# A change to a kernel

A Trainium2 kernel in raw Bass. Each change is traced through the code before it is run; then its result is given, and at the end why.

## The inputs

From the reference program:

~~~python
D_MODEL = 1024
BATCH = 1
SEQ = 256
DEPTH = 1
HEAD_DIM = 64
DIFF_WIDTH = D_MODEL // 2
DIFF_V_DIM = 2 * HEAD_DIM
N_DIFF_HEADS = DIFF_WIDTH // DIFF_V_DIM
MOBA_WIDTH = D_MODEL - DIFF_WIDTH
N_MOBA_HEADS = MOBA_WIDTH // HEAD_DIM
MIX_WIDTH = DIFF_WIDTH + MOBA_WIDTH
DQ_COLS = N_DIFF_HEADS * 2 * HEAD_DIM
DK_COLS = N_DIFF_HEADS * 2 * HEAD_DIM
DV_COLS = N_DIFF_HEADS * DIFF_V_DIM
MQ_COLS = N_MOBA_HEADS * HEAD_DIM
MK_COLS = N_MOBA_HEADS * HEAD_DIM
MV_COLS = N_MOBA_HEADS * HEAD_DIM
IN_WIDTH = DQ_COLS + DK_COLS + DV_COLS + MQ_COLS + MK_COLS + MV_COLS
Q_BLOCK = 128
MOBA_Q_BLOCK = 64
MOBA_BLOCK = 256
MOBA_TOPK = 3
N_BUCKETS = 32
MAX_DISTANCE = 128
N_BIAS_HEADS = N_DIFF_HEADS + N_MOBA_HEADS
N_GROUPS = 4
EXPERTS_PER_GROUP = 8
N_EXPERTS = N_GROUPS * EXPERTS_PER_GROUP
EXPERT_TOPK = 2
EXPERT_FF = D_MODEL // 2
EPS = 1e-6
NEG = -1e30
kernel_name = "hymba_diff_moba_hmoe_block"
_drawn_inputs = setup_inputs
def setup_inputs(seed: int = 0) -> dict:
    key = jax.random.key(seed)
    ks = jax.random.split(key, 24)
    f32 = jnp.float32
    nrm = lambda k, shape, s: jax.random.normal(k, shape, f32) * s
    gain = lambda k, shape: 1.0 + 0.05 * jax.random.normal(k, shape, f32)
    d = D_MODEL
    return {
        "x": nrm(ks[0], (BATCH, SEQ, d), 1.0),
        "c": nrm(ks[1], (BATCH, d), 1.0),
        "w_ada": nrm(ks[2], (DEPTH, d, 6 * d), 0.5 * d ** -0.5),
        "b_ada": nrm(ks[3], (DEPTH, 6 * d), 0.01),
        "pre_mix_gain": gain(ks[4], (DEPTH, d)),
        "post_mix_gain": gain(ks[5], (DEPTH, d)),
        "pre_ffn_gain": gain(ks[6], (DEPTH, d)),
        "post_ffn_gain": gain(ks[7], (DEPTH, d)),
        "w_in": nrm(ks[8], (DEPTH, d, IN_WIDTH), d ** -0.5),
        "lambda_q1": nrm(ks[9], (DEPTH, HEAD_DIM), 0.1),
        "lambda_k1": nrm(ks[10], (DEPTH, HEAD_DIM), 0.1),
        "lambda_q2": nrm(ks[11], (DEPTH, HEAD_DIM), 0.1),
        "lambda_k2": nrm(ks[12], (DEPTH, HEAD_DIM), 0.1),
        "diff_head_gain": gain(ks[13], (DEPTH, DIFF_V_DIM)),
        "w_out": nrm(ks[14], (DEPTH, MIX_WIDTH, d), MIX_WIDTH ** -0.5),
        "rel_bias": nrm(ks[15], (N_BUCKETS, N_BIAS_HEADS), 0.5),
        "w_group": nrm(ks[16], (DEPTH, d, N_GROUPS), d ** -0.5),
        "b_group": nrm(ks[17], (DEPTH, N_GROUPS), 0.01),
        "w_expert": nrm(ks[18], (DEPTH, d, N_EXPERTS), d ** -0.5),
        "b_expert": nrm(ks[19], (DEPTH, N_EXPERTS), 0.01),
        "w_gate": nrm(ks[20], (DEPTH, N_EXPERTS, d, EXPERT_FF), d ** -0.5),
        "w_up": nrm(ks[21], (DEPTH, N_EXPERTS, d, EXPERT_FF), d ** -0.5),
        "w_down": nrm(ks[22], (DEPTH, N_EXPERTS, EXPERT_FF, d), EXPERT_FF ** -0.5),
    }
def setup_inputs(seed=0):
    import zlib
    import numpy as np
    out = dict(_drawn_inputs(seed))
    spreads = {}
    factors = {'post_ffn_gain': 4.15,
     'lambda_q1': 8.0,
     'lambda_k1': 2.767,
     'b_group': 3.262,
     'b_expert': 2.959}
    for name, (base, spread) in spreads.items():
        noise = np.random.default_rng([zlib.crc32(name.encode()), seed]).standard_normal(out[name].shape)
        drawn = base * np.exp(spread * noise) if base else spread * noise
        out[name] = jnp.asarray(drawn.astype(out[name].dtype))
    for name, factor in factors.items():
        out[name] = (out[name] * factor).astype(out[name].dtype)
    return out
~~~

## The kernel

This version passes the check below. Parts that the changes do not touch are left out, as marked.

~~~python
import math
from contextlib import ExitStack
import concourse.bass as bass
from concourse import mybir
P = 128
SEQ, D = 256, 1024
TT = SEQ // P
DC = D // P
HEAD = 64
N_DIFF, N_MOBA = 4, 8
N_BIAS = N_DIFF + N_MOBA
PAIRS = N_DIFF + N_MOBA // 2
# ... lines 13 to 15 left out
FF = D // 2
FC = FF // P
# ... lines 18 to 31 left out
def prologue_units():
    halves = [[("first", part, 2 * half + j) for part in (1, 0) for j in range(2)]
# ... lines 34 to 64 left out
def build(nc, x, c, w_ada, b_ada, pre_mix_gain, post_mix_gain, pre_ffn_gain, post_ffn_gain, w_in,
# ... lines 66 to 70 left out
    with ctx:
        def sb(name, shape, dt=f32, at=ctx):
            return at.enter_context(nc.sbuf_tensor(name, shape, dt))
        def sem(name):
            return ctx.enter_context(nc.semaphore(name))
# ... lines 76 to 80 left out
        X = sb("X", [P, TT, D])
        with nc.sbuf_tensor("Hn", [P, TT, D], f32) as h:
            Hn = h
# ... lines 84 to 95 left out
        st = sb("st", [P, 64])
# ... lines 97 to 103 left out
        def gates(part):
            return PG[:, 0:N_EXPERTS, 1 + part, :].rearrange("p e t -> p t e")
# ... lines 106 to 121 left out
        before = gain[:, 0, 0:P]
# ... lines 123 to 133 left out
        GU = sb("GU", [P, 2 * FF])
# ... lines 135 to 140 left out
        OH = sb("OH", [P, 2, TT, 2 * SLOTS], bf16)
        ST = sb("ST", [P, 2, SEQ], f32r)
        gcol = sb("gcol", [P, 2])
        WH += [sb(f"WH{slot}", [P, UW], f32r) for slot in range(EARLY_SPLITS, SPLITS)]
        junk = W[0][:, 0:D]
        PS = ctx.enter_context(nc.psum_tensor("PS", [P, 8, 512], f32))
        OUT = PS[:, 0:4, :].rearrange("p (t n) f -> p t (n f)", t=TT)
        ACC = PS[:, 4:8, :].rearrange("p (t n) f -> p t (n f)", t=TT)
        line_dram = nc.dram_tensor("line_dram", [N_BIAS, 3 * P], f32).ap()
        unit_in = [sem(f"unit_in{s}") for s in range(RING)]
        spare_in = sem("spare_in")
        ada_used, first_used, win_used = sem("ada_used"), sem("first_used"), sem("win_used")
        first_in = {n: sem(f"first_in{n}") for n, unit in enumerate(UNITS) if unit[0] == "first"}
        bank_zero = sem("bank_zero")
        c_mm, gain_mm, gcol_ready, scale_mm, scale_ready, shift_mm, shift_ready, hT_act, hT_dve = (
            sem(n) for n in ("c_mm", "gain_mm", "gcol_ready", "scale_mm", "scale_ready", "shift_mm", "shift_ready", "hT_act", "hT_dve"))
        xT_mm = sem("xT_mm")
        x_in = [sem(f"x_in{t}") for t in range(TT)]
        c_in, ada_b_in, ada_b_rest, pre_gain_in, gain_in, tab_in, lam_in = (
            sem(n) for n in ("c_in", "ada_b_in", "ada_b_rest", "pre_gain_in", "gain_in", "tab_in", "lam_in"))
        router_in, hgain_in, line_out, toe_in = (sem(n) for n in ("router_in", "hgain_in", "line_out", "toe_in"))
        mod_zero, rest_zero, consts, table_set, pool_step = (sem(n) for n in ("mod_zero", "rest_zero", "consts", "table_set", "pool_step"))
        c_silu, mod_mm, mod_row = (sem(n) for n in ("c_silu", "mod_mm", "mod_row"))
        stat_sq, stat_std, stat_inv = sem("stat_sq"), sem("stat_std"), sem("stat_inv")
        h_ready, hT_mm, hT_ready = sem("h_ready"), sem("hT_mm"), sem("hT_ready")
        proj_ready, lam_sum, lam_exp, lam_ready = (sem(n) for n in ("proj_ready", "lam_sum", "lam_exp", "lam_ready"))
        score_mm, score_read, negmax, exp_ready, prob_ready = (sem(n) for n in ("score_mm", "score_read", "negmax", "exp_ready", "prob_ready"))
        pt_mm, pt_ready, pv_mm, y_ready = (sem(n) for n in ("pt_mm", "pt_ready", "pv_mm", "y_ready"))
        sq_mm, rms_ready, inv_rms, diag_ready, rms_mm, ydiff_ready = (
            sem(n) for n in ("sq_mm", "rms_ready", "inv_rms", "diag_ready", "rms_mm", "ydiff_ready"))
# ... lines 171 to 176 stand in the diff
        hi_ready, lo_ready, split_used = sem("hi_ready"), sem("lo_ready"), sem("split_used")
        onehot_ready, prep_mm, gather_mm, scatT_ready, xt_ready = (
            sem(n) for n in ("onehot_ready", "prep_mm", "gather_mm", "scatT_ready", "xt_ready"))
        gu_read, gt_mm, silu_ready, hid_step, hid_ready = (
            sem(n) for n in ("gu_read", "gt_mm", "silu_ready", "hid_step", "hid_ready"))
        zero_ready, xh_ready, part_ready, rest_ready, h3_ready = (
            sem(n) for n in ("zero_ready", "xh_ready", "part_ready", "rest_ready", "h3_ready"))
        yh_ready, yl_ready, scat_mm = sem("yh_ready"), sem("yl_ready"), sem("scat_mm")
        gu_half, down_half, yh_half, yl_half = sem("gu_half"), sem("down_half"), sem("yh_half"), sem("yl_half")
        cur_ready, pass_shift, final_row, stored = sem("cur_ready"), sem("pass_shift"), sem("final_row"), sem("stored")
        final_scaled = sem("final_scaled")
        gained, warm = sem("gained"), sem("warm")
        block = ctx.enter_context(nc.Block())
        def projection_bank(b, half):
            return 4 + half if b == 1 else half
        def value_bank(g):
            return 6 + g % 2 if g < N_DIFF else 6
        def output_chunk(g):
            return g if g < N_DIFF else 4 + g
        ON_TENSOR = (2, 3, 6, 7)
        FIRST_DONE = {(1, 0): 2, (1, 1): 4, (0, 0): 8, (0, 1): 13, (1, 2): 17, (1, 3): 21, (0, 2): 25, (0, 3): 30}
        def by_pairs(eng, pair):
            pair(0)
            with eng.Fori(1, LAST_PAIR) as i:
                pair(i)
            pair(LAST_PAIR)
        def most_tokens(eng):
            eng.wait_ge(placed, 1)
            return eng.value_load(maxcnt[0:1, 0:1], min_val=0, max_val=SEQ)
        def more_passes(eng, most, one_pass, p=1):
# ... lines 207 to 241 left out
        def _(sp):
            def load(n, source):
                k = source.shape[1]
                sp.dma_start(W[slot_of(n)][:].rearrange("p (k f) -> p k f", k=k), source).then_inc(unit_in[slot_of(n)], 16)
            def wait_reader(n):
                kind, a, b = UNITS[n]
                if kind == "first":
                    sp.wait_ge(first_used, FIRST_DONE[a, b])
                    if a == 1:
                        sp.wait_ge(scale_mm, b // 2 + 1)
                elif kind == "ada":
                    sp.wait_ge(ada_used, ADA_ORDER.index(UNITS[n]) + 1)
                elif kind == "win":
                    sp.wait_ge(win_used, 2 * (a + 1))
                else:
                    sp.wait_ge(out_mm, TT)
            for n, (kind, a, b) in enumerate(UNITS):
                if n >= RING:
                    wait_reader(n - RING)
                    sp.wait_ge(unit_in[slot_of(n - IN_FLIGHT)], 16 * uses_of(n - IN_FLIGHT))
                elif n >= AHEAD:
                    sp.wait_ge(unit_in[n - AHEAD], 16)
                if kind == "first":
                    at = a * D + b // 2 * HALF
                    rows = w_ada[0].rearrange("(k p) n -> p k n", p=P)[:, 4 * (b % 2):4 * (b % 2) + 4, at:at + HALF]
                    for pair, landed in ((0, first_in[n]), (1, unit_in[n])):
                        sp.dma_start(W[n][:, 2 * pair * HALF:2 * (pair + 1) * HALF].rearrange("p (k f) -> p k f", k=2),
                                     rows[:, 2 * pair:2 * pair + 2, :]).then_inc(landed, 16)
                elif kind == "ada":
                    load(n, w_ada[0, b * P:(b + 1) * P, a * UW:(a + 1) * UW].rearrange("p (k f) -> p k f", k=1))
                elif kind == "win":
                    load(n, w_in[0].rearrange("(h k p) n -> h p k n", h=2, p=P)[b][:, :, a * 512:(a + 1) * 512])
                else:
                    load(n, w_out[0].rearrange("(h k p) n -> h p k n", h=4, p=P)[a])
            def stream(p):
                first = N_EXPERTS * p * UPE
                for u in range(2 * UPE):
                    if p == 0:
                        wait_reader(BASE + u - RING)
                    else:
                        sp.wait_ge(split_used, first + u + 1 - RING)
                    if p == 0 and u == SPARE:
                        load(BASE + u, unit_source(2 + u // UPE, u % UPE))
                    else:
                        load(BASE + u, unit_source(u // UPE, u % UPE))
                if p == 0:
                    sp.wait_ge(h3_ready, TT)
                    sp.dma_start(Hn[:].rearrange("p t (two f) -> p (t two) f", two=2), unit_source(SPARE // UPE, SPARE % UPE)).then_inc(spare_in, 16)
                    for u in range(2 * UPE):
                        if u != SPARE:
                            sp.wait_ge(split_used, u + 1)
                            load(BASE + u, unit_source(2 + u // UPE, u % UPE))
                with sp.Fori(2 if p == 0 else 1, N_EXPERTS // 2) as i:
                    for u in range(2 * UPE):
                        sp.wait_ge(split_used, i * (2 * UPE) + (first + u + 1 - RING))
                        load(BASE + u, unit_source(i * 2 + u // UPE, u % UPE))
            stream(0)
            more_passes(sp, most_tokens(sp), stream)
# ... lines 300 to 306 stand in the diff
        def _(pool):
            def on_all(row, n):
                return bass.AP(row.tensor, row.offset, [[0, P], [1, n]])
            nc.gpsimd.memset(ones[:], 1.0).then_inc(pool_step, 1)
            nc.gpsimd.memset(epsb[:], EPS).then_inc(consts, 1)
            pool.wait_ge(pool_step, 1)
            nc.gpsimd.affine_select(out=ident[:], in_=ones[:], compare_op=ALU.is_equal, fill=0.0, base=0,
                                    pattern=[[-1, P]], channel_multiplier=1).then_inc(consts, 1)
            nc.gpsimd.affine_select(out=before, in_=ones[:], compare_op=ALU.is_gt, fill=0.0, base=0,
                                    pattern=[[1, P]], channel_multiplier=-1).then_inc(consts, 1)
            nc.gpsimd.iota(slot_no[:], pattern=[[0, 2], [1, SLOTS]], base=0, channel_multiplier=0,
                           allow_small_or_imprecise_dtypes=True).then_inc(consts, 1)
            nc.gpsimd.iota(num32[:], pattern=[[0, TT], [1, N_EXPERTS]], base=-64, channel_multiplier=0,
                           allow_small_or_imprecise_dtypes=True).then_inc(consts, 1)
            nc.gpsimd.memset(S[:, 0, 0, 0:2 * P], 0.0).then_inc(bank_zero, 1)
            nc.gpsimd.memset(MOD[:, 2 * D:], 0.0).then_inc(rest_zero, 1)
            nc.gpsimd.memset(line[:], NEG).then_inc(pool_step, 1)
            pool.wait_ge(pool_step, 2)
            pool.wait_ge(tab_in, 16)
            spread = buckets()
            for lo, hi, b in spread:
                nc.gpsimd.tensor_scalar(line[:, P - 1 + lo:P + hi], ones[0:N_BIAS, 0:1].to_broadcast([N_BIAS, hi - lo + 1]),
                                        tabT[:, b:b + 1], None, ALU.mult).then_inc(table_set, 1)
            pool.wait_ge(table_set, len(spread))
            pool.dma_start(line_dram, line[:]).then_inc(line_out, 16)
            pool.wait_ge(line_out, 16)
            pool.wait_ge(unit_in[slot_of(UNIT_AT["win", 2, 1])], 16 * uses_of(UNIT_AT["win", 2, 1]))
            pool.dma_start(toe[:], bass.AP(line_dram.tensor, 0, [[1, P], [3 * P, N_BIAS], [1, SEQ]])).then_inc(toe_in, 16)
            pool.wait_ge(unit_in[slot_of(UNIT_AT["win", 5, 1])], 16 * uses_of(UNIT_AT["win", 5, 1]))
            with nc.allow_non_contiguous_dma(reason="router columns"):
# ... lines 337 to 345 left out
            nc.gpsimd.tensor_tensor(stack2[:], ident[:, 0:SLOTS], ident[:, SLOTS:P], ALU.add).then_inc(consts, 1)
# ... lines 347 to 353 left out
            nc.gpsimd.tensor_tensor(diag, ident[:].rearrange("p (o q) -> p o q", o=1).to_broadcast([P, n, P]),
                                    st[:, 56:56 + n].rearrange("p (n o) -> p n o", o=1).to_broadcast([P, n, P]),
                                    ALU.mult).then_inc(diag_ready, 1)
            pool.wait_ge(gain_in, 48)
            pool.wait_ge(mod_row, 1)
            nc.gpsimd.tensor_tensor(MOD[:, 2 * D:3 * D], MOD[:, 2 * D:3 * D], gain[:, 1, :], ALU.mult).then_inc(gained, 1)
            pool.wait_ge(mod_row, 3)
            nc.gpsimd.tensor_tensor(MOD[:, 4 * D:5 * D], MOD[:, 4 * D:5 * D], gain[:, 2, :], ALU.mult).then_inc(gained, 1)
            pool.wait_ge(mod_row, 4)
            nc.gpsimd.tensor_tensor(G2[:], G2[:], MOD[:, 5 * D:], ALU.mult).then_inc(gained, 1)
            def column(e, buf):
                nc.gpsimd.tensor_copy(cur[:, buf, :], PG[:, bass.ds(e, 1), 0, :].rearrange("p e t -> p (e t)")).then_inc(cur_ready, 1)
            def prepare(e, buf, m, n):
                pool.wait_ge(cur_ready, m)
                if not isinstance(n, int) or n:
                    pool.wait_ge(onehot_ready, n * (TT + 1))
                column(e + 1, 1 - buf)
                for t in range(TT):
                    nc.gpsimd.tensor_scalar(OH[:, buf, t, :], slot_no[:], cur[:, buf, t:t + 1], None,
                                            ALU.is_equal).then_inc(onehot_ready, 1)
                nc.gpsimd.tensor_copy(cur16[:, buf, :, :], PG[:, bass.ds(e, 1), 1:4, :].rearrange("p e a t -> p (e a) t")).then_inc(onehot_ready, 1)
            def one_pass(p):
                at = (N_EXPERTS + 1) * p
                if p == 0:
                    pool.wait_ge(placed, 1)
                    nc.gpsimd.tensor_copy(cur[:, 1, :], PG[:, 1, 0, :]).then_inc(cur_ready, 2)
                    pool.wait_ge(gates_ready, 1)
                    nc.gpsimd.tensor_copy(cur16[:, 0, :, :], PG[:, 0, 1:4, :]).then_inc(onehot_ready, TT + 1)
                else:
                    pool.wait_ge(pass_shift, p)
                    pool.wait_ge(prep_mm, N_EXPERTS * p)
                    pool.wait_ge(cur_ready, at)
                    column(0, 0)
                    prepare(0, 0, at + 1, N_EXPERTS * p)
                prepare(1, 1, at + 2, N_EXPERTS * p + 1)
                with pool.Fori(1, N_EXPERTS // 2) as i:
                    for odd in (0, 1):
                        n = experts_before(i, odd, p)
# ... lines 392 to 397 stand in the diff
                return bass.AP(row.tensor, row.offset, [[0, P], [1, n]])
            with nc.allow_non_contiguous_dma(reason="small columns"):
                act.dma_start(cR, c.rearrange("b (k p) -> (b k) p", p=P)).then_inc(c_in, 16)
                act.dma_start(gainR, pre_mix_gain.rearrange("b (k p) -> (b k) p", p=P)).then_inc(pre_gain_in, 16)
                act.dma_start(scaleR, b_ada[:, D:2 * D].rearrange("b (k p) -> (b k) p", p=P)).then_inc(ada_b_in, 16)
                act.dma_start(shiftR, b_ada[:, 0:D].rearrange("b (k p) -> (b k) p", p=P)).then_inc(ada_b_in, 16)
                for t in range(TT):
                    act.dma_start(X[:, t, :], x[0, t * P:(t + 1) * P, :]).then_inc(x_in[t], 16)
                act.wait_ge(c_mm, 1)
                nc.scalar.activation(cS[:], PS[:, 0, 0:DC], ACT.Silu).then_inc(c_silu, 1)
                act.dma_start(tabT[:], rel_bias.rearrange("b h -> h b")).then_inc(tab_in, 16)
                act.wait_ge(rest_zero, 1)
                act.dma_start(MOD[0:1, 2 * D:], b_ada[:, 2 * D:]).then_inc(ada_b_rest, 16)
                act.wait_ge(gain_mm, 1)
                nc.scalar.copy(gcols[:], PS[:, 1, 0:DC]).then_inc(gcol_ready, 1)
            def root_mean(n, source, squares):
                nc.scalar.activation(squares, source, ACT.Square, accum_out=st[:, n:n + 1]).then_inc(stat_sq, 1)
                act.wait_ge(stat_sq, n + 1)
                nc.scalar.activation(st[:, n:n + 1], st[:, n:n + 1], ACT.Sqrt, bias=epsb[:], scale=1.0 / D).then_inc(stat_std, 1)
            act.wait_ge(consts, 1)
            nc.scalar.activation(st[:, 14:15], epsb[:], ACT.Sqrt).then_inc(warm, 1)
            for t in range(TT):
                act.wait_ge(x_in[t], 16)
                root_mean(t, X[:, t, :], Hn[:, t, :])
            for t in range(TT):
                act.wait_ge(stat_inv, t + 1)
                nc.scalar.mul(Hn[:, t, :], X[:, t, :], st[:, 48 + t:49 + t]).then_inc(h_ready, 1)
            act.wait_ge(xT_mm, 2 * TT)
            for half in range(2):
                act.wait_ge(scale_ready, half + 1)
# ... lines 428 to 433 left out
            def projection(half):
# ... lines 435 to 437 left out
                if b in (2, 5):
                    nc.scalar.copy(Hn[:, h, (b // 3) * 512:(b // 3) * 512 + 512], bank).then_inc(proj_ready, 1)
                else:
                    chunk = {0: 0, 1: 4, 3: 8, 4: 12}[b] + 2 * h
                    bank = bank.rearrange("p (s t) -> p s t", t=SEQ)
                    nc.scalar.mul(qkT[:, chunk:chunk + 2, :], bank,
                                  HEAD ** -0.5 if b in (0, 3) else 1.0).then_inc(proj_ready, 1)
            def exps(g):
                act.wait_ge(negmax, 2 * (g + 1))
                for m in range(2):
                    for t, cols in ((0, slice(0, P)), (1, slice(P, 3 * P))):
                        col = 16 + 8 * (g % 2) + 2 * t + m
                        nc.scalar.activation(S[:, g % 2, m, cols], S[:, g % 2, m, cols], ACT.Exp,
                                             bias=st[:, col:col + 1],
                                             accum_out=st[:, col + 4:col + 5]).then_inc(exp_ready, 1)
# ... lines 453 to 475 left out
            nc.scalar.activation(st[:, 10:12], st[:, 8:10], ACT.Exp).then_inc(lam_exp, 1)
# ... lines 477 to 489 left out
            def mod_row_copy(part):
                act.wait_ge(mod_mm, part - 1)
                into = MOD[:, part * D:(part + 1) * D]
                if part == 4:
# ... lines 494 to 507 left out
            nc.scalar.activation(st[:, 56:64], PS[:, 7, 0:N_DIFF * TT], ACT.Sqrt, bias=epsb[:],
# ... lines 509 to 524 left out
            def first_part(t):
                act.wait_ge(h_ready, 3 + t)
                nc.scalar.copy(H3[:, 0, t, :], Hn[:, t, :]).then_inc(part_ready, 1)
            def half_square(n, source, half):
                cols = slice(half * FF, half * FF + FF)
                nc.scalar.activation(sq[:, cols], source[:, cols], ACT.Square, accum_out=st[:, 16 + n:17 + n]).then_inc(stat_sq if half else y_sq, 1)
            def half_root(n, count):
                act.wait_ge(y_sum, count)
                nc.scalar.activation(st[:, n:n + 1], st[:, n:n + 1], ACT.Sqrt, bias=epsb[:], scale=1.0 / D).then_inc(stat_std, 1)
# ... lines 534 to 536 left out
            root_mean(3, X[:, 0, :], sq)
# ... lines 538 to 546 left out
            half_square(2, X[:, 1, :], 0)
            act.wait_ge(x2_ready, 3)
            half_square(3, X[:, 1, :], 1)
# ... lines 550 to 553 left out
            for t in range(TT):
                act.wait_ge(rest_ready, t + 1)
                nc.scalar.copy(H3[:, 1, t, :], Hn[:, t, :]).then_inc(part_ready, 1)
# ... lines 557 to 560 left out
            nc.scalar.activation(st[:, 44:46], st[:, 44:46], ACT.Exp).then_inc(pair_exp, 1)
            first_high(5)
            nc.scalar.activation(st[:, 15:16], epsb[:], ACT.Silu).then_inc(warm, 1)
            act.wait_ge(pos_mm, 1)
            def one_pass(p):
                if p:
                    act.wait_ge(scat_mm, N_EXPERTS * p)
                def split_high(i, odd, u):
# ... lines 569 to 574 left out
                    source = Hn[:].rearrange("p t f -> p (t f)") if is_spare(i, odd, u, p) else W[ring_slot(odd, u)][:]
                    nc.scalar.copy(WH[(UPE * odd + u) % SPLITS][:], source).then_inc(hi_ready, 1)
                def output_high(buf, units):
                    act.wait_ge(split_used, units)
                    nc.scalar.mul(YH[:], PS[:, 2:4, :].rearrange("p b f -> p (b f)"),
# ... lines 580 to 583 left out
                def gate_half(n):
                    act.wait_ge(split_used, n * UPE + 2)
                    nc.scalar.copy(GU[:, 0:FF], PS[:, 0, :]).then_inc(gu_half, 1)
                def up_half(n):
                    act.wait_ge(split_used, n * UPE + 4)
                    nc.scalar.copy(GU[:, FF:2 * FF], PS[:, 1, :]).then_inc(gu_read, 1)
                def last_output(half, units):
# ... lines 591 to 594 left out
                    nc.scalar.mul(YH[:, half * FF:(half + 1) * FF], PS[:, 2 + half, :], gcol[:, 1:2]).then_inc(yh_ready if half else yh_half, 1)
# ... lines 596 to 608 left out
                        if turn:
                            up_half(n - 1)
                        tokens(n)
                        split_high(i, odd, 0)
                        split_high(i, odd, 1)
                        if turn or p:
                            slots(n, odd, turn == 2 or p)
                        split_high(i, odd, 2)
                        if turn:
                            output_high(1 - odd, units_before(i, odd, p, 0))
                        split_high(i, odd, 3)
                        gate_half(n)
                        if not (turn or p):
                            slots(n, odd, False, 3)
                        split_high(i, odd, 4)
                        split_high(i, odd, 5)
                        silu(n)
                by_pairs(act, pair)
                end = N_EXPERTS * (p + 1)
                up_half(end - 1)
                nc.scalar.activation(st[:, 14:15], epsb[:], ACT.Sqrt).then_inc(warm, 1)
                last_output(0, UPE * end)
                last_output(1, UPE * end)
                if p:
                    act.wait_ge(scat_mm, end)
            most = most_tokens(act)
            one_pass(0)
            more_passes(act, most, one_pass)
            act.wait_ge(scat_mm, N_EXPERTS)
            root_mean(6, ACC[:, 0, :], junk)
            act.wait_ge(final_scaled, 1)
            root_mean(7, ACC[:, 1, :], junk)
        @block.vector
        def _(dve):
            steps = [0]
            def link(ins):
                steps[0] += 1
                ins.then_inc(dve_step, 1)
                dve.wait_ge(dve_step, steps[0])
            def ada(n):
                _, a, k = ADA_ORDER[n]
                at = UNIT_AT[ADA_ORDER[n]]
                dve.wait_ge(unit_in[slot_of(at)], 16 * uses_of(at))
                if n:
                    dve.wait_ge(ada_used, n)
                m = MOD[:, a * UW:(a + 1) * UW]
                nc.vector.scalar_tensor_tensor(m, W[slot_of(at)][:, :], cS[:, k:k + 1], m,
                                               ALU.mult, ALU.add).then_inc(ada_used, 1)
            first_ops = [0]
            def first(part, k, half, begin=0, end=HALF):
                at = UNIT_AT["first", part, 2 * half + k // 4]
                dve.wait_ge((unit_in if k % 4 > 1 else first_in)[at], 16)
                if first_ops[0]:
                    dve.wait_ge(first_used, first_ops[0])
                m = MOD[:, part * D + half * HALF + begin:part * D + half * HALF + end]
                w = W[slot_of(at)][:, k % 4 * HALF + begin:k % 4 * HALF + end]
                first_ops[0] += 1
                if k == 0:
                    nc.vector.tensor_scalar(m, w, cS[:, k:k + 1], None, ALU.mult).then_inc(first_used, 1)
                    return
                nc.vector.scalar_tensor_tensor(m, w, cS[:, k:k + 1], m, ALU.mult, ALU.add).then_inc(first_used, 1)
            dve.wait_ge(c_silu, 1)
            def inverse(n):
                dve.wait_ge(stat_std, n + 1)
                nc.vector.reciprocal(st[:, 48 + n:49 + n], st[:, n:n + 1]).then_inc(stat_inv, 1)
            for half in range(2):
# ... lines 675 to 686 left out
                nc.vector.scalar_tensor_tensor(scol[:, four], PS[:, 2, 0:4], 1.0, gcols[:, four], ALU.add, ALU.mult).then_inc(scale_ready, 1)
# ... lines 688 to 694 left out
                for k in (4 * half + 2, 4 * half + 3):
                    nc.vector.tensor_scalar(hT[:, k, :], PS[:, 4 + k // 2, (k % 2) * SEQ:(k % 2 + 1) * SEQ],
                                            scol[:, k:k + 1], shcol[:, k:k + 1], ALU.mult, ALU.add).then_inc(hT_dve, 1)
# ... lines 698 to 701 left out
            link(nc.vector.tensor_tensor(lams[:, 0:2, :], lams[:, 0:2, :], lams[:, 2:4, :], ALU.mult))
            nc.vector.tensor_reduce(st[:, 8:10], lams[:, 0:2, :], AX.X, ALU.add).then_inc(lam_sum, 1)
# ... lines 704 to 706 left out
            link(nc.vector.tensor_tensor(st[:, 12:13], st[:, 11:12], st[:, 10:11], ALU.subtract))
            link(nc.vector.tensor_scalar(st[:, 13:14], st[:, 12:13], -LAMBDA_INIT, None, ALU.add))
            dve.wait_ge(hgain_in, 16)
            link(nc.vector.tensor_scalar(hgain[:], hgain[:], 1.0 - LAMBDA_INIT, None, ALU.mult))
            dve.wait_ge(toe_in, 16)
            def scores(g):
# ... lines 713 to 716 left out
                for t, cols, j in ((0, slice(0, P), slice(P - 1, None, -1)), (1, slice(P, 3 * P), slice(2 * P - 1, None, -1))):
# ... lines 718 to 722 left out
                    nc.vector.tensor_tensor(S[:, g % 2, :, cols], PS[:, 2:4, cols], bias, ALU.add).then_inc(score_read, 1)
                for t, cols in ((0, slice(0, P)), (1, slice(P, 3 * P))):
                    dve.wait_ge(score_read, 2 * g + 1 + t)
                    nc.vector.tensor_reduce(st[:, s0 + 2 * t:s0 + 2 * t + 2], S[:, g % 2, :, cols], AX.X, ALU.max,
                                            negate=True).then_inc(negmax, 1)
            def probabilities(g):
# ... lines 729 to 731 left out
                link(nc.vector.reciprocal(st[:, inv:inv + 4], st[:, s0 + 4:s0 + 8]))
                if g < N_DIFF:
                    for t in range(2):
                        link(nc.vector.tensor_tensor(st[:, 40 + t:41 + t], st[:, inv + 2 * t + 1:inv + 2 * t + 2], st[:, 13:14], ALU.mult))
                for t, cols in ((0, slice(0, P)), (1, slice(P, 3 * P))):
                    for m in range(2):
                        e = S[:, g % 2, m, cols]
                        r = st[:, inv + 2 * t + m:inv + 2 * t + m + 1]
                        if g < N_DIFF and m == 1:
                            r = st[:, 40 + t:41 + t]
                        ins = nc.vector.tensor_scalar(e, e, r, None, ALU.mult)
# ... lines 743 to 746 left out
                    if g < N_DIFF:
                        nc.vector.tensor_tensor(S[:, g % 2, 0, cols], S[:, g % 2, 0, cols], S[:, g % 2, 1, cols],
                                                ALU.add).then_inc(prob_ready, 2)
# ... lines 750 to 757 left out
            nc.vector.reciprocal(st[:, 56:64], st[:, 56:64]).then_inc(inv_rms, 1)
            def scale_diff(half):
                dve.wait_ge(rms_mm, half + 1)
                yd = qkT[:, 2 * half:2 * half + 2, :].rearrange("p h t -> p (h t)")
                nc.vector.scalar_tensor_tensor(yd, yd, hgain[:], PS[:, 7, :], ALU.mult, ALU.mult).then_inc(ydiff_ready, 1)
# ... lines 763 to 772 left out
            link(nc.vector.tensor_tensor(Hn[:, 0, :], OUT[:, 0, :], MOD[:, 2 * D:3 * D], ALU.mult))
            inverse(2)
            dve.wait_ge(stat_inv, 3)
            nc.vector.scalar_tensor_tensor(X[:, 0, :], Hn[:, 0, :], st[:, 50:51], X[:, 0, :], ALU.mult, ALU.add).then_inc(x2_ready, 1)
            dve.wait_ge(x2_ready, 1)
            link(nc.vector.tensor_tensor(Hn[:, 0, :], X[:, 0, :], MOD[:, 4 * D:5 * D], ALU.mult))
            inverse(3)
            dve.wait_ge(stat_inv, 4)
            nc.vector.scalar_tensor_tensor(Hn[:, 0, :], Hn[:, 0, :], st[:, 51:52], MOD[:, 3 * D:4 * D],
                                           ALU.mult, ALU.add).then_inc(h_ready, 1)
            def row_half(half):
                return slice(half * FF, half * FF + FF)
            def row_sum(n):
# ... lines 786 to 788 left out
                nc.vector.tensor_tensor(st[:, n:n + 1], st[:, a:a + 1], st[:, a + 1:a + 2], ALU.add).then_inc(y_sum, 1)
            def scaled_out(half):
                dve.wait_ge(stat_sq if half else y_sq, 5 if half else 1)
                cols = row_half(half)
                return nc.vector.tensor_tensor(Hn[:, 1, cols], OUT[:, 1, cols], MOD[:, 2 * D + half * FF:2 * D + half * FF + FF], ALU.mult)
# ... lines 794 to 797 left out
            dve.wait_ge(stat_inv, 5)
            for half in range(2):
                cols = row_half(half)
                nc.vector.scalar_tensor_tensor(X[:, 1, cols], Hn[:, 1, cols], st[:, 52:53], X[:, 1, cols],
                                               ALU.mult, ALU.add).then_inc(x2_ready, 1)
            for half in range(2):
                cols = row_half(half)
                dve.wait_ge(x2_ready, 2 + half)
                link(nc.vector.tensor_tensor(Hn[:, 1, cols], X[:, 1, cols], MOD[:, 4 * D + half * FF:4 * D + half * FF + FF], ALU.mult))
            row_sum(5)
            inverse(5)
            dve.wait_ge(stat_inv, 6)
            for half in range(2):
                cols = row_half(half)
                nc.vector.scalar_tensor_tensor(Hn[:, 1, cols], Hn[:, 1, cols], st[:, 53:54], MOD[:, 3 * D + half * FF:3 * D + half * FF + FF],
                                               ALU.mult, ALU.add).then_inc(h_ready if half else h_half, 1)
            for t in range(TT):
                dve.wait_ge(hT_mm, 2 * (t + 1))
                dve.wait_ge(part_ready, t + 1)
                nc.vector.tensor_tensor(Hn[:, t, :], Hn[:, t, :], H3[:, 0, t, :], ALU.subtract).then_inc(rest_ready, 1)
            nc.vector.memset(GU[:, 0:256], 0.0).then_inc(zero_ready, 1)
            def last_part(t):
                dve.wait_ge(part_ready, TT + t + 1)
                nc.vector.tensor_tensor(H3[:, 2, t, :], Hn[:, t, :], H3[:, 1, t, :], ALU.subtract).then_inc(h3_ready, 1)
# ... lines 822 to 829 left out
            def first_of(vals, most, k, n):
                a, b = rt[:, k, :, 0:n], rt[:, k + 1, :, 0:n]
                link(nc.vector.tensor_tensor(a, vals, spread(most, n), ALU.is_equal))
                link(nc.vector.tensor_tensor(b, a, num32[:, :, 0:n], ALU.mult))
                link(nc.vector.tensor_reduce(st[:, 46:48], b, AX.X, ALU.min))
                link(nc.vector.tensor_tensor(a, num32[:, :, 0:n], spread(st[:, 46:48], n), ALU.is_equal))
# ... lines 836 to 838 left out
            gm, gw, m1, m2, d, t1 = (st[:, a:a + 2] for a in (32, 34, 36, 38, 44, 40))
            link(nc.vector.tensor_reduce(gm, G, AX.X, ALU.max))
            nc.vector.tensor_tensor(g4(0), G, spread(gm, N_GROUPS), ALU.subtract).then_inc(group_sub, 1)
            gsel = first_of(G, gm, 1, N_GROUPS)
            link(nc.vector.tensor_scalar(g4(3), gsel, -1.0, -NEG, ALU.add, ALU.mult))
            link(nc.vector.tensor_tensor(R[4].rearrange("p t (g j) -> p t g j", g=N_GROUPS),
                                         E.rearrange("p t (g j) -> p t g j", g=N_GROUPS),
                                         g4(3).rearrange("p t (g o) -> p t g o", o=1).to_broadcast([P, TT, N_GROUPS, PER_GROUP]),
                                         ALU.add))
            link(nc.vector.tensor_reduce(m1, R[4], AX.X, ALU.max))
            o1 = first_of(R[4], m1, 5, N_EXPERTS)
            link(nc.vector.scalar_tensor_tensor(R[7], o1, 3.0 * NEG, R[4], ALU.mult, ALU.add))
            link(nc.vector.tensor_reduce(m2, R[7], AX.X, ALU.max))
            nc.vector.tensor_tensor(d, m2, m1, ALU.subtract).then_inc(pair_sub, 1)
            o2 = first_of(R[7], m2, 8, N_EXPERTS)
            nc.vector.tensor_tensor(m16[:], o1, o2, ALU.add).then_inc(routed, 1)
# ... lines 855 to 858 left out
            link(nc.vector.scalar_tensor_tensor(R[1], place, 1.0, m16[:], ALU.add, ALU.mult))
            link(nc.vector.tensor_scalar(posm[:, :, 0:N_EXPERTS], R[1], -1.0, None, ALU.add))
            for t in range(TT):
                nc.vector.tensor_scalar(OH[:, 0, t, :], slot_no[:], PG[:, 0, 0, t:t + 1], None, ALU.is_equal).then_inc(first_onehot, 1)
            nc.vector.tensor_reduce(maxcnt[:], PS[0:1, 1, 64:64 + N_EXPERTS], AX.X, ALU.max).then_inc(placed, 1)
            def gate_parts():
                dve.wait_ge(group_exp, 1)
                link(nc.vector.tensor_reduce(gw, g4(0), AX.X, ALU.add))
                link(nc.vector.reciprocal(gw, gw))
                dve.wait_ge(pair_exp, 1)
                link(nc.vector.tensor_scalar(t1, d, 1.0, None, ALU.add))
                link(nc.vector.reciprocal(t1, t1))
                link(nc.vector.tensor_tensor(t1, t1, gw, ALU.mult))
                link(nc.vector.tensor_tensor(d, d, t1, ALU.mult))
                link(nc.vector.tensor_tensor(R[6], o1, spread(t1, N_EXPERTS), ALU.mult))
                link(nc.vector.tensor_tensor(R[9], o2, spread(d, N_EXPERTS), ALU.mult))
                link(nc.vector.tensor_tensor(R[3], R[6], R[9], ALU.add))
                for part in range(3):
                    if part < 2:
                        link(nc.vector.tensor_copy(gate16[:], R[3]))
                        link(nc.vector.tensor_copy(gates(part), gate16[:]))
                        link(nc.vector.tensor_tensor(R[3], R[3], gates(part), ALU.subtract))
                    else:
                        nc.vector.tensor_copy(gates(part), R[3]).then_inc(gates_ready, 1)
            first_low(4)
            def one_pass(p):
                if p:
                    dve.wait_ge(scat_mm, N_EXPERTS * p)
                    dve.wait_ge(onehot_ready, (TT + 1) * N_EXPERTS * p)
                    nc.vector.tensor_scalar(PG[:, :, 0, :], PG[:, :, 0, :], -float(SLOTS), None, ALU.add).then_inc(pass_shift, 1)
                def split_low(i, odd, u):
# ... lines 890 to 894 left out
                    if is_spare(i, odd, u, p):
                        source, low = Hn[:].rearrange("p t f -> p (t f)"), HnL[:]
                    nc.vector.tensor_tensor(low, source,
                                            WH[(UPE * odd + u) % SPLITS][:].bitcast(f32), ALU.subtract).then_inc(lo_ready, 1)
                def output_low(buf, done):
                    dve.wait_ge(yh_ready, done)
                    nc.vector.scalar_tensor_tensor(YL[:], PS[:, 2:4, :].rearrange("p b f -> p (b f)"), gcol[:, buf:buf + 1],
                                                   YH[:].bitcast(f32), ALU.mult, ALU.subtract).then_inc(yl_ready, 1)
                def last_output(half, done):
                    cols = slice(half * FF, (half + 1) * FF)
# ... lines 905 to 908 left out
                    nc.vector.scalar_tensor_tensor(YL[:, cols], PS[:, 2 + half, :], gcol[:, 1:2], YH[:, cols].bitcast(f32),
                                                   ALU.mult, ALU.subtract).then_inc(yl_ready if half else yl_half, 1)
# ... lines 911 to 914 left out
                def hidden(n):
# ... lines 916 to 918 left out
                    nc.vector.tensor_tensor(HT[:, :, 0, :], SG[:].rearrange("p (k s) -> p k s", k=FC),
                                            PS[:, 0, FC * SLOTS:].rearrange("p (k s) -> p k s", k=FC), ALU.mult).then_inc(hid_step, 1)
                    nc.vector.tensor_tensor(whole, SG[:], PS[:, 0, FC * SLOTS:], ALU.mult).then_inc(hid_step, 1)
# ... lines 922 to 926 left out
                        turn = turn_in_pass(i, odd)
                        tokens_low(n)
                        if turn:
                            hidden(n - 1)
                        elif not p:
                            gate_parts()
                            first_low(5)
                        for u in (0, 1, 2):
                            split_low(i, odd, u)
                        if turn:
                            output_low(1 - odd, n)
                        for u in (3, 4):
                            split_low(i, odd, u)
                        split_low(i, odd, 5)
                        if is_last(i, odd):
                            hidden(n)
                by_pairs(dve, pair)
                last_output(0, N_EXPERTS * (p + 1))
                last_output(1, N_EXPERTS * (p + 1))
                if p:
                    dve.wait_ge(scat_mm, N_EXPERTS * (p + 1))
            most = most_tokens(dve)
            one_pass(0)
            more_passes(dve, most, one_pass)
            dve.wait_ge(scat_mm, N_EXPERTS)
            nc.vector.tensor_tensor(Hn[:, 1, :], ACC[:, 1, :], G2[:], ALU.mult).then_inc(final_scaled, 1)
            dve.wait_ge(stat_sq, 7)
            link(nc.vector.tensor_tensor(Hn[:, 0, :], ACC[:, 0, :], G2[:], ALU.mult))
            dve.wait_ge(final_scaled, 1)
# ... lines 956 to 962 stand in the diff
        @block.tensor
        def _(pe):
            def arrived(unit):
                at = UNIT_AT[unit]
                pe.wait_ge(unit_in[slot_of(at)], 16 * uses_of(at))
            pe.wait_ge(consts, 5)
            def sum_rows(parts, first_bank):
                for b, part in enumerate(parts):
                    last = nc.tensor.matmul(PS[:, first_bank + b, :], ones[:], part, start=True, stop=True)
                last.then_inc(mod_mm, 1)
            def mod_parts(a):
                return [MOD[:, a * D + 512 * b:a * D + 512 * b + 512] for b in range(2)]
            def column(out, rows, gate):
                pe.wait_ge(gate, 16)
                return nc.tensor.matmul(out, rows, ident[0:DC, 0:DC], start=True, stop=True)
            column(PS[:, 0, 0:DC], cR, c_in).then_inc(c_mm, 1)
            column(PS[:, 1, 0:DC], gainR, pre_gain_in).then_inc(gain_mm, 1)
            def transpose_h(t, before_h, bank):
                pe.wait_ge(h_ready, before_h + t + 1)
                for half in range(2):
                    for k in range(4):
                        last = nc.tensor.transpose(PS[:, bank + 2 * t + half, k * P:(k + 1) * P],
                                                   Hn[:, t, (4 * half + k) * P:(4 * half + k + 1) * P], ident[:])
                    last.then_inc(hT_mm, 1)
            def add_rows(out, part, k):
                return nc.tensor.matmul(out, MOD[:, part * D + k * P:part * D + (k + 1) * P], ones[:, 0:1],
                                        start=False, stop=True, skip_group_check=True)
            def scale_columns(half):
                if half == 0:
# ... lines 992 to 1031 left out
            for t in range(TT):
                pe.wait_ge(h_ready, t + 1)
                for half in range(2):
                    for k in range(4 * half, 4 * half + 4):
                        last = nc.tensor.transpose(PS[:, 4 + k // 2, (k % 2) * SEQ + t * P:(k % 2) * SEQ + (t + 1) * P],
                                                   Hn[:, t, k * P:(k + 1) * P], ident[:])
# ... lines 1038 to 1104 left out
            def weigh_values(g):
# ... lines 1106 to 1113 left out
                if g < N_DIFF:
                    jobs = [(0, slice(0, P), Hn[:, 0, g * P:(g + 1) * P], Hn[:, 1, g * P:(g + 1) * P])]
                else:
                    jobs = []
                    for m in range(2):
                        c0 = 512 + (2 * (g - N_DIFF) + m) * HEAD
                        jobs.append((m, slice(64 * m, 64 * m + 64), Hn[:, 0, c0:c0 + HEAD], Hn[:, 1, c0:c0 + HEAD]))
# ... lines 1121 to 1209 left out
            for t in range(TT):
                if t:
                    turn_over(4, 7)
                    for half, ready, count in ((0, h_half, 1), (1, h_ready, 4)):
                        pe.wait_ge(ready, count)
                        for k in range(4):
                            last = nc.tensor.transpose(PS[:, 6 + half, k * P:(k + 1) * P],
                                                       Hn[:, 1, (4 * half + k) * P:(4 * half + k + 1) * P], ident[:])
# ... lines 1218 to 1242 left out
            def one_pass(p):
                def gather(n, buf, turn):
# ... lines 1245 to 1250 left out
                    for k in range(DC):
                        for t in range(TT):
                            for part in range(3):
                                last = nc.tensor.matmul(PS[:, 2, k * SLOTS:(k + 1) * SLOTS], H3[:, part, t, k * P:(k + 1) * P],
                                                        OH[:, buf, t, 0:SLOTS], start=(t == 0 and part == 0),
                                                        stop=(t == TT - 1 and part == 2))
# ... lines 1257 to 1270 left out
                def prepare(n, buf, bank=1):
# ... lines 1272 to 1274 left out
                    for t in range(TT):
                        for part in range(3):
                            last = nc.tensor.matmul(PS[:, bank, SEQ:SEQ + 1], OH[:, buf, t, :], cur16[:, buf, part, t:t + 1],
                                                    start=(t == 0 and part == 0), stop=(t == TT - 1 and part == 2))
# ... lines 1279 to 1297 left out
                def last_down(n):
                    pe.wait_ge(hid_ready, n + 1)
                    for half in range(2):
                        for u in (4, 5):
                            for high in (True, False):
                                pe.wait_ge(hi_ready if high else lo_ready, n * UPE + u + 1)
                                w = WH[(UPE + u) % SPLITS][:] if high else WL[ring_slot(0, UPE + u)][:]
                                for kk in range(2):
                                    k = 2 * (u - 4) + kk
                                    at = kk * D + half * FF
                                    last = nc.tensor.matmul(PS[:, 2 + half, :], HT[:, k, :, :].rearrange("p a s -> p (a s)"),
                                                            w[:, at:at + FF], start=(k == 0 and high), stop=(k == FC - 1 and not high))
# ... lines 1310 to 1312 left out
                def last_scatter(n):
                    for half in range(2):
                        for y, ready, part in ((YH, yh_ready, yh_half), (YL, yl_ready, yl_half)):
                            if half == 0:
                                pe.wait_ge(part, p + 1)
                            else:
                                pe.wait_ge(ready, n + 1)
                            for t in range(TT):
                                last = nc.tensor.matmul(PS[:, 4 + 2 * t + half, :], ST[:, 1, t * P:(t + 1) * P],
                                                        y[:, half * FF:(half + 1) * FF],
# ... lines 1323 to 1393 left out
~~~

## The check

Each version is built for the chip and then run in the instruction-level simulator with its race detector on. The run must end, and the outputs must be finite and agree with the reference within bounds. A version can fail by a data race, a semaphore race, a deadlock, NaN or inf, wrong values, a read of memory that it has not written, or a refusal by the build. The simulator fills memory that was never written with NaN and refuses most reads of bytes that still belong to an earlier tile.

## Change 1, to the kernel above

~~~diff
--- before.py
+++ after.py
@@ -171,6 +171,7 @@
         out_mm, x2_ready, logit_mm, dve_step = (sem(n) for n in ("out_mm", "x2_ready", "logit_mm", "dve_step"))
         group_sub, group_exp, pair_sub, pair_exp = (sem(n) for n in ("group_sub", "group_exp", "pair_sub", "pair_exp"))
         gate_turned = sem("gate_turned")
+        shared_row = sem("shared_row")
         out_half, y_sq, y_sum, h_half = sem("out_half"), sem("y_sq"), sem("y_sum"), sem("h_half")
         first_onehot, gates_ready, pg_filled = (sem(n) for n in ("first_onehot", "gates_ready", "pg_filled"))
         routed, pos_mm, placed = (sem(n) for n in ("routed", "pos_mm", "placed"))
@@ -300,7 +301,10 @@
             out_v = out[0].rearrange("(t p) d -> p t d", p=P)
             for part in range(2 * TT):
                 t, cols = part // 2, slice(part % 2 * 512, part % 2 * 512 + 512)
-                sp.wait_ge(final_row, part + 1)
+                if part == 1:
+                    sp.wait_ge(shared_row, 1)
+                else:
+                    sp.wait_ge(final_row, max(part, 1))
                 sp.dma_start(out_v[:, t, cols], Hn[:, t, cols]).then_inc(stored, 16)
             sp.wait_ge(stored, 16 * 2 * TT)
         @block.gpsimd
@@ -392,6 +396,9 @@
                         pool.wait_ge(prep_mm, n - 1)
                         prepare(i * 2 + odd, odd, i * 2 + (odd + 1 + at), n)
             all_passes(pool, one_pass)
+            pool.wait_ge(stat_inv, 7)
+            nc.gpsimd.scalar_tensor_tensor(Hn[:, 0, FF:], Hn[:, 0, FF:], st[:, 54:55], X[:, 0, FF:],
+                                           ALU.mult, ALU.add).then_inc(shared_row, 1)
         @block.scalar
         def _(act):
             def broadcast(row, n):
@@ -956,7 +963,7 @@
             for t in range(TT):
                 inverse(6 + t)
                 dve.wait_ge(stat_inv, 7 + t)
-                for half in range(2):
+                for half in range(1 + t):
                     cols = slice(half * 512, half * 512 + 512)
                     nc.vector.scalar_tensor_tensor(Hn[:, t, cols], Hn[:, t, cols], st[:, 54 + t:55 + t], X[:, t, cols],
                                                    ALU.mult, ALU.add).then_inc(final_row, 1)
~~~

### Trace

1. Hunks in the diff's order.
   - The semaphore list gains `shared_row`.
   - The SP store loop: part 1 waits `shared_row` at 1; the others wait `final_row` at `max(part, 1)`.
   - The Pool program, after `all_passes(pool, one_pass)`, gains a wait on `stat_inv` at 7 and a `scalar_tensor_tensor` on `Hn[:, 0, FF:]`, `st[:, 54:55]` and `X[:, 0, FF:]`, incrementing `shared_row`.
   - The DVE final loop runs `range(1 + t)` halves instead of two.

2. Which halves are still computed? In the DVE loop, t=0 gives `range(1)`, half 0, columns 0:512 with scalar `st[:, 54:55]`. t=1 gives `range(2)`, columns 0:512 and 512:1024 with `st[:, 55:56]`. The missing piece is t=0, columns 512:1024. `FF = D // 2` is 512, so `Hn[:, 0, FF:]` is exactly that piece, and Pool uses column 54 with the same MULT then ADD. All four quarters are written once.

3. Do the SP counts match? `final_row` now ends at 3: value 1 after (t0, half 0), 2 after (t1, half 0), 3 after (t1, half 1).
   - part 0: max(0,1)=1, stores t0 0:512.
   - part 1: `shared_row` 1, stores t0 512:1024.
   - part 2: 2, stores t1 0:512.
   - part 3: 3, stores t1 512:1024.

   Each wait covers the writer of the stored bytes. All `final_row` increments come from one engine, and every instruction in that stretch is a strict FIFO entry on DVE, so part 3's 3 cannot be met early. `stored` still reaches 64, which is what the last SP wait asks.

4. Can Pool read `Hn[:, 0, FF:]` before DVE has written it? The writer is `link(nc.vector.tensor_tensor(Hn[:, 0, :], ACC[:, 0, :], G2[:], ALU.mult))`. `link` increments `dve_step` on completion and makes DVE wait for that count. Only afterwards does DVE reach `dve.wait_ge(final_scaled, 1)` and `inverse(6)`, whose reciprocal increments `stat_inv`. The increment to 7 therefore comes after the product has landed, and Pool's wait inherits that order.

5. Is 7 the right count, or could an earlier increment meet it? `inverse(n)` adds one and waits `stat_std` at n+1. DVE's printed waits before the final loop are 3 after `inverse(2)`, 4 after `inverse(3)`, 5 before the second tile's update, and 6 after `inverse(5)`. So `inverse(6)` brings it to 7, exactly when `st[:, 54:55]` is complete. `inverse(7)` writes column 55 and raises the count to 8, which does not disturb a >= wait and leaves column 54 alone.

6. Is `X[:, 0, FF:]` settled? Its last printed write is the `X[:, 0, :]` update with `then_inc(x2_ready, 1)`, followed by `dve.wait_ge(x2_ready, 1)` on DVE, long before `stat_inv` 7. The order reaches Pool through the same wait. No later X write is printed.

7. Does Pool's in-place write collide with anything running? DVE meanwhile touches `Hn[:, 0, 0:512]` and `Hn[:, 1, :]`, disjoint columns or tile. ACT's `root_mean(7, ACC[:, 1, :], junk)` writes `W[0]` and `st` column 7. The other Hn store is part 0, columns 0:512. The earlier spare-unit use of Hn precedes DVE's overwrite of those same bytes, which Pool follows. No overlap remains.

8. Pool's neighbour: the instructions in front of it write `cur`, `OH` and `cur16`, none of which is read here. The Trainium skill's GPSIMD page warns that consecutive Pool instructions do not order the cores across partitions; this operation reads its own partitions and data made by DVE behind a wait, so the warning does not bite.

9. Legality: all operands are SBUF fp32, starting at partition 0, with a [P,1] pointer scalar, so Pool's lack of PSUM access is not met. Pool already takes pointer scalars in `tensor_scalar` and two SBUF tensors in `tensor_tensor`. Those are related forms, not proof for this opcode; the Trainium skill does not say whether Pool accepts `scalar_tensor_tensor`. This remains an unclosed build risk. The port shared with DVE costs only time.

10. Could it hang? Pool needs `stat_inv` 7 from DVE, DVE needs `stat_std` 7 from ACT's `root_mean(6, ...)`, and neither waits on `shared_row`. SP is the only waiter and nothing waits on SP's final stores. The body of `all_passes` is left out, but previously the Pool program ended there and no printed line awaits work behind it. No cycle forms.

11. Weighing: no ordering, count or value fault appears. The riskiest access is Pool's in-place read of `Hn[:, 0, FF:]`, closed by `pool.wait_ge(stat_inv, 7)` standing behind the `link` on its producer. The residual doubt is the opcode on Pool. The forecast is a pass.

Verdict before the run: it passes the check (chance of passing: 84 in 100).

### Result

The version was refused by the build.

~~~text
ValueError: I-1044: Engine Pool is invalid for TensorScalarPtr instruction. Must be DVE. A scalar_tensor_tensor runs only on the Vector engine (DVE), and the compiler refuses the program. Use nc.vector.scalar_tensor_tensor
  line 1398, in kernel: build(nc, *args)
  line 310, in build: @block.gpsimd
  line 400, in _: nc.gpsimd.scalar_tensor_tensor(Hn[:, 0, FF:], Hn[:, 0, FF:], st[:, 54:55], X[:, 0, FF:],
~~~

## Trying a fix

Step 9 left this opcode as an open build risk, and I-1044 settles it: line 400's `nc.gpsimd.scalar_tensor_tensor` is a TensorScalarPtr that Pool cannot run. A repair needs the multiply and the add in forms Pool already builds, `tensor_scalar` and `tensor_tensor`, with a wait between them.

~~~diff
--- before.py
+++ after.py
@@ -303,5 +303,5 @@
                 t, cols = part // 2, slice(part % 2 * 512, part % 2 * 512 + 512)
                 if part == 1:
-                    sp.wait_ge(shared_row, 1)
+                    sp.wait_ge(shared_row, 2)
                 else:
                     sp.wait_ge(final_row, max(part, 1))
@@ -398,6 +398,7 @@
             all_passes(pool, one_pass)
             pool.wait_ge(stat_inv, 7)
-            nc.gpsimd.scalar_tensor_tensor(Hn[:, 0, FF:], Hn[:, 0, FF:], st[:, 54:55], X[:, 0, FF:],
-                                           ALU.mult, ALU.add).then_inc(shared_row, 1)
+            nc.gpsimd.tensor_scalar(Hn[:, 0, FF:], Hn[:, 0, FF:], st[:, 54:55], None, ALU.mult).then_inc(shared_row, 1)
+            pool.wait_ge(shared_row, 1)
+            nc.gpsimd.tensor_tensor(Hn[:, 0, FF:], Hn[:, 0, FF:], X[:, 0, FF:], ALU.add).then_inc(shared_row, 1)
         @block.scalar
         def _(act):
~~~

Both Pool forms already stand in the kernel: a `tensor_scalar` with a pointer scalar and a `tensor_tensor` add. The wait at 1 orders the sum after the product, and part 1's store now waits for 2, so it cannot take the bare product. The new count is the main risk; a hidden fault in the left-out body of `all_passes` is the other. Neither weighs much. Chance of passing: 93 in 100.

The patched version passed the check.

The run confirms that the build accepts `tensor_scalar` and `tensor_tensor` on Pool here, and that the counts, order and values hold in the simulator; the patched version was not run on a chip. The patch cures the fault: the quarter stays on Pool, and the wait at 1 starts the in-place sum only after the product is complete. It gives up the single fused instruction. Another place to mend is the multiply, which ACT could issue as `nc.scalar.mul` with its own semaphore.

## Why change 1 failed

The deciding rule comes from the message of the build: a `scalar_tensor_tensor` runs only on the Vector engine. No operand, count or wait enters into it; the opcode and the engine suffice. Before the change, the final loop issued both halves of tile 0 as `nc.vector.scalar_tensor_tensor`, the same arithmetic on the engine that has the instruction.

On a chip. The build refuses this version, so no program exists and nothing reaches a chip.

The trace in hindsight. Step 9 found the right place and left it as "an unclosed build risk". Step 11 then shrank it to "residual doubt" and forecast a pass. The likeness to Pool's `tensor_scalar` with a pointer scalar and its `tensor_tensor` was admitted to be no proof, yet it did not keep the forecast from a pass.

The printed code gave a hint: every `scalar_tensor_tensor` shown in the kernel is on `nc.vector`, while the printed Pool compute uses other instructions: `memset`, `iota`, `affine_select`, `tensor_copy`, `tensor_scalar`, `tensor_tensor`. That pattern does not prove the rule, but the new line was the only printed use of this instruction off DVE.

The counts in steps 2 to 6 are right: `final_row` reaches 3, `stat_inv` stands at 7 when column 54 is complete, `stored` reaches 64. The failing version never ran them; the patched version ran with them and passed, with `shared_row` now reaching 2. Two sentences of the trace are too broad, without effect on the result. Step 6 says "No later X write is printed", but `X[:, 1, cols]` is updated later; that is the other row tile and leaves `X[:, 0, FF:]` alone. Step 7 calls part 0 the other Hn store, but parts 2 and 3 also store from `Hn[:, 1, :]`, which is disjoint from Pool's bytes. Step 10 is also wrong that nothing waits on SP's final stores: SP itself does, with `sp.wait_ge(stored, 16 * 2 * TT)`. No other printed engine does, so no cycle comes of it.

To carry over. When a change moves an instruction to another engine, check that this exact instruction exists there: `scalar_tensor_tensor` is refused on Pool even though `tensor_scalar` with a pointer scalar and `tensor_tensor` are accepted there.
